# A change to a kernel

A Trainium2 kernel in raw Bass. Each change is traced through the code before it is run; then its result is given, and at the end why.

## The inputs

From the reference program:

~~~python
D_MODEL = 1024
BATCH = 1
SEQ = 512
DEPTH = 2
GRID_W = 64
CTX_LEN = 256
HEAD_DIM = 64
ROPE_THETA = 10000.0
EPS = 1e-6
Q_BLOCK = 128
A_Q_HEADS = 8
A_KV_HEADS = 2
A_WIDTH = A_Q_HEADS * HEAD_DIM
A_KV_WIDTH = A_KV_HEADS * HEAD_DIM
B_WIDTH = D_MODEL // 2
B_WINDOWS = (2, 4, 8, 16)
B_GROUPS = len(B_WINDOWS)
B_GROUP_W = B_WIDTH // B_GROUPS
EVEN_IN = A_WIDTH + 2 * A_KV_WIDTH + B_WIDTH
EVEN_MIX = A_WIDTH + B_WIDTH
C_Q_HEADS = 16
C_KV_HEADS = 4
C_WIDTH = C_Q_HEADS * HEAD_DIM
C_KV_WIDTH = C_KV_HEADS * HEAD_DIM
ODD_IN = C_WIDTH + 2 * C_KV_WIDTH
WINDOW = 128
N_SIDE = WINDOW // Q_BLOCK
BAND_BLOCKS = 2 * N_SIDE + 1
BAND_LEN = BAND_BLOCKS * Q_BLOCK
FFN_HIDDEN = int(math.ceil(8 * D_MODEL / 3 / 256)) * 256
N_EVEN = (DEPTH + 1) // 2
N_ODD = DEPTH // 2
NORM_EPS = 1e-6
A_HEADS = 8
A_NOPE = 64
A_ROPE = 32
A_KV_RANK = 128
A_V_DIM = 64
A_SCALE = (A_NOPE + A_ROPE) ** -0.5
IDX_HEADS = 8
IDX_DIM = 64
TOPK_MAX = 256
B_HEADS = 4
B_QK_DIM = 64
C_HEADS = 16
def setup_inputs(seed=0):
    out = dict(first_inputs(seed))
    for name, value in second_inputs(seed + 1).items():
        if name != "x":
            out[name + "_2"] = value
    return out
def setup_inputs(seed=0):
    import zlib
    import numpy as np
    out = dict(_drawn_inputs(seed))
    spreads = {}
    factors = {'g_pre_mix': 2.685,
     'we_q_gain': 8.0,
     'we_k_gain': 8.0,
     'wo_sink': 64.0,
     'norm_mix_2': 6.447,
     'norm_ffn_2': 6.014,
     'norm_final_2': 8.096,
     'ev_kv_gain_2': 8.0,
     'ev_lambda_2': 7.579,
     'ev_subln_2': 8.0,
     'od_cmp_pe_2': 4.639}
    for name, (base, spread) in spreads.items():
        noise = np.random.default_rng([zlib.crc32(name.encode()), seed]).standard_normal(out[name].shape)
        drawn = base * np.exp(spread * noise) if base else spread * noise
        out[name] = __import__('jax').numpy.asarray(drawn.astype(out[name].dtype))
    for name, factor in factors.items():
        out[name] = (out[name] * factor).astype(out[name].dtype)
    return out
~~~

## The kernel

This version passes the check below. Parts that the changes do not touch are left out, as marked.

~~~python
import math
from contextlib import ExitStack, contextmanager
import numpy as np
import concourse.bass as bass
from concourse import mybir
F32 = mybir.dt.float32
F32R = mybir.dt.float32r
BF16 = mybir.dt.bfloat16
ALU = mybir.AluOpType
ACT = mybir.ActivationFunctionType
AX = mybir.AxisListType
P = 128
D = 1024
DC = D // P
SEQ = 512
CTX = 256
TOK = SEQ + CTX
QT = SEQ // P
HD = 64
# ... lines 20 to 40 left out
    def __init__(self, eng, sem):
        self.eng, self.sem, self.n, self.i, self.per, self.base = eng, sem, 0, None, 0, 0
# ... lines 43 to 65 left out
        self.sems = {}
        self.counted = []
        self.slab_count = 0
        self.side_in = 0
# ... lines 70 to 77 left out
    def reserve(self, name, n):
        self.sem(name)
        if name not in self.counted:
            self.counted.append(name)
            self.total[name] = 1
        base = self.total[name]
        self.total[name] = base + n
        return base
# ... lines 86 to 90 left out
    def at(self, name, shape, dt, offset):
        return self.nc.alloc_sbuf_tensor_at(name, shape, dt, offset=self.base0 + offset)
# ... lines 93 to 95 left out
    def __init__(self, kit):
        self.kit = kit
        self.prev = self.next = None
        kit.stages.append(self)
    def sync(self, sp):
        pass
    def tensor(self, pe):
        pass
    def vector(self, dve, chain):
        pass
    def scalar(self, act, chain):
        pass
# ... lines 108 to 110 left out
    def __init__(self, kit):
        super().__init__(kit)
        kit.reserve("w_lo_ready", 2)
        kit.reserve("slab_mm", 2)
        kit.reserve("psum_free0", 1)
        kit.reserve("psum_free1", 1)
        kit.reserve("o_free", 2)
# ... lines 118 to 123 left out
    def __init__(self, kit, cols, shift, groups, hi, lo, twice=False):
        self.kit, self.cols, self.shift, self.groups, self.hi, self.lo, self.twice = kit, cols, shift, groups, hi, lo, twice
        self.T = groups[-1][1]
        self.shift_at = (SEQ, TOK + 2) if twice else (self.T,)
        self.b = {n: kit.reserve(n, c) for n, c in (("pre_hi", DC), ("pre_lo", DC), ("mean_ready", 1), ("r_ready", 1))}
# ... lines 129 to 146 left out
        at = slice(c, c + 1) if isinstance(c, int) else bass.ds(c, 1)
# ... lines 148 to 152 left out
        at = slice(c, c + 1) if isinstance(c, int) else bass.ds(c, 1)
# ... lines 154 to 163 left out
    def __init__(self, kit, w, cols_in, x_in, consts_in, rest_in, masks):
        super().__init__(kit)
        self.w, self.cols_in, self.x_in, self.consts_in, self.rest_in, self.masks = w, cols_in, x_in, consts_in, rest_in, masks
        for name in ("cols_in", "x_in", "consts_in", "rest_in", "silu_0", "silu_c", "mod_mm", "mod_row", "mod_turn", "mod_done", "x_sq", "x_acc"):
            kit.sem(name)
        for c in range(DC):
            kit.sem(f"mod_in{c}")
        self.pre = Pre(kit, kit.scale_mix[:, 0], kit.shift_mix[:, 0], X_CTX, kit.h_hi, kit.h_lo)
# ... lines 172 to 175 left out
        for dst, src in self.cols_in:
            sp.dma_start(dst, src).then_inc(k.sems["cols_in"], 16)
        chunk(0)
        for dst, src in self.x_in:
# ... lines 180 to 182 left out
        for dst, src in self.consts_in:
# ... lines 184 to 187 left out
        for dst, src in self.rest_in:
# ... lines 189 to 255 left out
def modulated(k, dve, l, name, groups):
    part = ("shift_mix", "scale_mix", "gate_mix", "shift_ffn", "scale_ffn", "gate_ffn").index(name)
    gain = (None, 0, 1, None, 2, 3)[part]
    dst = (k.shift_mix, k.scale_mix, k.gate_mix, k.shift_ffn, k.scale_ffn, k.gate_ffn)[part]
# ... lines 260 to 268 left out
class ModRows:
    def __init__(self, kit, w, first, count, per, groups, parts, gated=False):
        self.kit, self.w, self.first, self.per, self.groups, self.parts = kit, w, first, per, groups, parts
# ... lines 272 to 281 left out
    def load(self, act, m, i, e):
# ... lines 283 to 288 left out
    def sums(self, dve, m, i, e):
# ... lines 290 to 301 left out
    def finish(self, dve, chain):
        k = self.kit
        at = slice(self.first, self.first + self.turns * self.per)
# ... lines 305 to 309 left out
def spread_columns(pe, k, out, cols, g, width):
    n = P // g
    for i in range(width // P):
        for e in range(g):
            ins = pe.matmul(out[e * n:(e + 1) * n, i * P:(i + 1) * P], cols[:, i * g + e:i * g + e + 1].to_broadcast([P, n]), k.ident[:], start=True, stop=True)
    return ins
# ... lines 316 to 319 left out
def means(pe, k, bank, squares, T, start=True, stop=True):
    for g, (t0, t1) in enumerate(((0, SEQ), (SEQ, T))[:1 + (T > SEQ)]):
        ins = pe.matmul(k.ps[:, bank + g, 0:t1 - t0], k.ones[:], squares[:, t0:t1], start=start, stop=stop, skip_group_check=True)
    return ins
def inverse_root(act, chain, k, out, mean):
    chain.link(act.activation(out, mean, ACT.Ln, bias=k.eps[:, 0:1]))
    return act.activation(out, out, ACT.Exp, scale=-0.5)
class Gate(Stage):
    def __init__(self, kit, groups, cols, norm_cols, shift, hi, lo, twice=False):
        super().__init__(kit)
        self.groups, self.cols, self.T = groups, cols, groups[-1][1]
        kit.stages[-2].feed(self)
        self.b = {n: kit.reserve(n, c) for n, c in (("y_mean", 1), ("y_rstd", 1), ("gate_t", DC), ("gate_x", DC), ("sq_ready", DC), ("sq_used", DC - 1))}
        self.pre = Pre(kit, norm_cols, shift, groups, hi, lo, twice)
# ... lines 334 to 369 left out
    def __init__(self, kit, src, cols, dst):
        super().__init__(kit)
        self.src, self.cols, self.dst, self.T = src, cols, dst, SEQ
        kit.stages[-2].feed(self)
        self.b = {n: kit.reserve(n, 1) for n in ("y_mean", "y_rstd")}
    def scalar(self, act, chain):
        k, r = self.kit, flat(self.kit.ps[:, 6:8])[:, :self.T]
        act.wait_ge(k.sems["y_mean"], self.b["y_mean"] + 1)
        inverse_root(act, chain, k, r, r).then_inc(k.sems["y_rstd"], 1)
    def vector(self, dve, chain):
        k, b, T = self.kit, self.b, self.T
        r = flat(k.ps[:, 6:8])
        dve.wait_ge(k.sems["y_rstd"], b["y_rstd"] + 1)
        for c in range(DC):
            dve.scalar_tensor_tensor(self.dst[:, c], self.src[:, c, 0:T], self.cols[:, 0, c:c + 1], r[:, 0:T], ALU.mult, ALU.mult)
class Linear(Stage):
    def __init__(self, kit, w, hi, lo, groups, mode, dst=None, segs=None, rows=None, norm=None, post=None, tiles=None, close=False, latent=()):
        super().__init__(kit)
        self.rows, self.norm, self.post = rows, norm, post
# ... lines 389 to 392 left out
        self.w, self.hi, self.lo, self.mode, self.dst = w, hi, lo, mode, dst
# ... lines 394 to 403 left out
        self.b_lo = kit.reserve("w_lo_ready", M)
# ... lines 405 to 430 left out
    def square(self, act, m, e):
        k, T = self.kit, self.T
        act.activation(k.f_sq[:, e % 2, :T].unsqueeze(1), self.tile(m), ACT.Square, scale=D ** -0.5).then_inc(k.sems["sq_ready"], 1)
# ... lines 434 to 456 left out
    def sync(self, sp):
        k = self.kit
        def load(m, i, e):
# ... lines 460 to 470 left out
    def high(self, act, m, i, e):
        k, s = self.kit, self.slot(e)
        act.wait_ge(k.sems[f"raw_in{s}"], self.turn(i, e) * 16 + 16)
        act.wait_ge(k.sems["slab_mm"], m + (self.b_mm - 1))
        act.activation(k.w_hi[:, s, 0:self.KT * P], k.w_raw[:, s, 0:self.KT * P], ACT.Copy).then_inc(k.sems["w_hi_ready"], 1)
    def first_high(self, act):
        self.high(act, 0, 0, 0)
        self.high(act, 1, 0, 1)
    def empty(self, eng, scale, m, e, last=False):
        k, s, T = self.kit, self.slot(e), self.T
        eng.wait_ge(k.sems["slab_mm"], m + (self.b_mm + 1))
        dst, src = self.tile(m), self.main(s).unsqueeze(1)
        tokens = self.tokens
        if self.norm:
            r = k.n_r[:, :T].unsqueeze(1)
            if self.latent and m in self.latent:
                tokens, two = X_ONLY, lambda ap: ap.rearrange("p (a b) -> p a b", a=2)
                dst, src, r = dst[:, :, 0:SEQ], k.ps[:, 2 * s:2 * s + 2, 0:SEQ // 2], two(k.n_r[:, 0:SEQ])
# ... lines 489 to 526 left out
        k, rows = self.kit, self.rows
# ... lines 528 to 598 left out
    def low(self, pool, m, i, e):
        k, s = self.kit, self.slot(e)
        pool.wait_ge(k.sems["w_hi_ready"], m + (self.b_hi + 1))
        ins = pool.tensor_tensor(k.w_lo[:, s, 0:self.KT * P], k.w_raw[:, s, 0:self.KT * P], k.w_hi[:, s, 0:self.KT * P].bitcast(F32), ALU.subtract)
        ins.then_inc(k.sems["w_lo_ready"], 1)
# ... lines 604 to 621 left out
    def two(self, pe, order):
        k, left, begun, low = self.kit, [sum(1 for x in order if isinstance(x, tuple) and x[0] == e) for e in range(2)], set(), set()
# ... lines 624 to 652 left out
    def products(self, pe):
        k = self.kit
        def tile(m, i, e, parts=None, wait=lambda part, c: None):
# ... lines 656 to 659 left out
            for g, (t0, t1) in enumerate(self.columns(m) if self.latent else self.groups):
                low = g > 0
                for n, (part, c) in enumerate(parts):
                    w, h = ((k.w_hi, self.hi), (k.w_hi, self.lo), (k.w_lo, self.hi))[part]
                    if part == 2 and not low:
                        pe.wait_ge(k.sems["w_lo_ready"], m + (self.b_lo + 1))
                        low = True
# ... lines 667 to 677 left out
        if isinstance(a, Split):
            def wait(part, c):
                if c in a.chunks and part == 0:
                    pe.wait_ge(k.sems["split_hi"], a.b + a.chunks.index(c) + 1)
                if c in a.chunks and part == 1:
                    pe.wait_ge(k.sems["split_lo"], a.b_lo + a.chunks.index(c) + 1)
# ... lines 684 to 699 left out
        if a and a.post:
            def sums():
                pe.wait_ge(k.sems["sq_used"], a.b_sum + a.M)
                means(pe, k, 4, k.n_acc, self.T).then_inc(k.sems["mean_ready"], 1)
# ... lines 704 to 720 left out
    def vector(self, dve, chain):
# ... lines 722 to 724 left out
        if self.mode == "gated":
            r = self.like(k.n_r)
            gate, up = self.slot(0), self.slot(1)
# ... lines 728 to 760 left out
        for m0, m1, scale in self.segs:
# ... lines 762 to 782 left out
class Rope(Stage):
    def __init__(self, kit, t, m0, m1, rot, table, hi=None, lo=None, lo0=0, T=SEQ):
# ... lines 785 to 792 left out
    def turns(self, eng, body, chain=None, per=0):
# ... lines 794 to 800 left out
    def at(self, m, first=None):
        first = self.m0 if first is None else first
        return bass.ds(m + first, 1) if not isinstance(m, int) else slice(first + m, first + m + 1)
# ... lines 804 to 806 left out
    def tensor(self, pe):
        k = self.kit
        def body(m, e):
            self.before(pe, "rot_sum", self.b_a, m, 2)
            pe.matmul(k.ps[:, e % 2, :], self.rot, self.t[:, self.at(m), 0:SEQ], start=True, stop=True).then_inc(k.sems["rot_mm"], 1)
        self.turns(pe, body)
# ... lines 813 to 829 left out
    def vector(self, dve, chain):
        k, T = self.kit, self.T
        def low(m, e):
            dve.wait_ge(k.sems["rot_hi"], m + (self.b_h + 1))
            dve.tensor_tensor(self.lo[:, self.at(m, self.lo0), 0:T], k.rot_q[:, e % 2, 0:T].unsqueeze(1), self.hi[:, self.at(m), 0:T].bitcast(F32),
                              ALU.subtract).then_inc(k.sems["rot_done"], 1)
# ... lines 836 to 862 left out
class RopeBeside:
# ... lines 864 to 866 left out
        self.kit, self.linear, self.half, self.table, self.rot_c, self.swapped = kit, linear, half, table, rot_c, swapped
# ... lines 868 to 875 left out
    def at(self, s):
        for n, tile in enumerate(self.tiles):
            if tile["slab"] == s:
                return n
        return None
    def count(self, name, n):
        return self.kit.sems[name], self.b[name] + n
    def split_no(self, n):
        return sum("lo" in tile for tile in self.tiles[:n + 1])
    def bank(self, n):
        return self.kit.ps[:, self.BANKS[n % len(self.BANKS)], :]
# ... lines 887 to 901 left out
    def tensor(self, pe, m):
        pass
# ... lines 904 to 912 left out
        S = self.kit.sems
# ... lines 914 to 951 left out
    def __init__(self, kit, linear, half, table, rot_c, swapped, tiles, first_v, v_tok, keys):
        super().__init__(kit, linear, half, table, rot_c, swapped, tiles)
        self.first_v, self.v_tok, self.keys = first_v, v_tok, keys
        self.b_keys = kit.reserve("keys_moved", 2)
        self.b_turned, self.b_tok = kit.reserve("v_turned", 4), kit.reserve("v_tok_in", 4)
# ... lines 957 to 972 left out
    def scalar(self, act, chain, m):
        super().scalar(act, chain, m)
        if self.copy(m):
            g, a, b = self.copy(m)
            act.wait_ge(*self.count("rot_hi", 2))
            act.activation(self.keys[g][64 * b:64 * b + 64, a, 0, :], self.tiles[g]["hi"][64 * a:64 * a + 64, :].bitcast(F32), ACT.Copy)
# ... lines 979 to 1000 left out
class CompressBeside(RopeBeside):
    BANKS = (4, 5)
    GATES, MAIN, SMALL = slice(0, 192), slice(192, 320), slice(320, 384)
    SCORES, TURNED, OUT, PAIRS, FIRST = 2, 3, 6, 8, 12
# ... lines 1005 to 1048 left out
        k, S = self.kit, self.kit.sems
# ... lines 1050 to 1070 left out
        k, S = self.kit, self.kit.sems
# ... lines 1072 to 1124 left out
    def scalar(self, act, chain, m):
        super().scalar(act, chain, m)
        k, S = self.kit, self.kit.sems
# ... lines 1128 to 1140 left out
        if m in (10, 11):
# ... lines 1142 to 1145 left out
            act.activation(k.gel[:, :, 0:CMP_N], self.bank7(self.MAIN).rearrange("p (g n) -> p g n", n=32)[:, :, 0:CMP_N], ACT.Gelu_apprx_tanh,
                           bias=k.pe_term[:, kind:kind + 1]).then_inc(S["comp_gel"], 1)
# ... lines 1148 to 1153 left out
        k, S = self.kit, self.kit.sems
# ... lines 1155 to 1188 left out
class ModBeside:
    def __init__(self, kit, linear, w, turns, loads, others=(), last=False):
        self.kit, self.linear, self.w, self.turns, self.loads, self.others, self.last = kit, linear, w, turns, loads, others, last
        self.made = set()
        linear.attach(self)
        for name in ("wide_in0", "wide_in1", "wide_used", "wide_row", "wide_turn"):
            kit.sem(name)
    def tensor(self, pe, m):
        k, S, n = self.kit, self.kit.sems, self.turns.get(m)
        if n is not None and n not in self.made:
# ... lines 1199 to 1210 left out
        k, S = self.kit, self.kit.sems
# ... lines 1212 to 1223 left out
    def vector(self, dve, chain, m):
        pass
    def finish(self, dve, chain):
# ... lines 1227 to 1233 left out
class FrontBeside:
    N, VALUES, HALVES = 5, 5, ((0, 0), (1, 1), (0, 1))
    def __init__(self, kit, first, linear, wide, rot, table, hi, lo, v_tok, keys, loads):
        self.kit, self.linear, self.wide, self.rot, self.table, self.hi, self.lo, self.v_tok = kit, linear, wide, rot, table, hi, lo, v_tok
        self.first, self.keys, self.loads = first, keys, loads
        kit.sem("side_in")
# ... lines 1240 to 1244 left out
    def count(self, name, n):
        return self.kit.sems[name], self.b[name] + n
# ... lines 1247 to 1250 left out
    def at(self, n):
        return self.linear.order[n]
    def cols(self, n):
        return slice(12 * (n % 2), 12 * (n % 2) + 12)
    def sums(self, q=0, width=12):
        return self.kit.ps[:, 5, CTX + q:CTX + q + width]
    def spread(self):
        return flat(self.kit.ps[:, 4:6])[:, :TOK]
    def tensor(self, pe, m):
        k, S = self.kit, self.kit.sems
# ... lines 1261 to 1292 left out
        k, S = self.kit, self.kit.sems
# ... lines 1294 to 1333 left out
    def vector(self, dve, chain, m):
        k, S = self.kit, self.kit.sems
# ... lines 1336 to 1345 left out
        if 0 <= n < self.N:
            gain, r = k.qk_gain[:, 2:3] if n == 0 else k.qk_gain[:, 0:1], self.spread()
# ... lines 1348 to 1371 left out
class LatentBeside(RopeBeside):
    BANKS = (6, 7)
    PAIRS, ROUNDS, LATENT, NOPE, VALUES = 4 * QT, TOPK // 8, 6, 8, 22
    def __init__(self, kit, linear, half, table, rot_c, swapped, tiles, loaded, w_uk):
        super().__init__(kit, linear, half, table, rot_c, swapped, tiles)
        self.loaded, self.w_uk = loaded, w_uk
        self.b_uk = kit.dma_count("uk_in", 1)
        self.b2 = {name: kit.reserve(name, n) for name, n in (
            ("iw_turned", 1), ("iw_in", 1), ("idx_mm", self.PAIRS), ("idx_relu", self.PAIRS), ("idx_acc", self.PAIRS),
            ("ckv_sq", 1), ("ckv_mean", 1), ("ckv_r", 1), ("ckv_n", 1), ("ckv_turned", 1), ("ckv_tok", 1),
            ("lat_mm", 4), ("lat_in", 4), ("vb_turned", 4), ("vb_in", 4), ("lam_dots", 1), ("lam_exp", 1))}
# ... lines 1383 to 1390 left out
        k, S = self.kit, self.kit.sems
# ... lines 1392 to 1442 left out
        k, S = self.kit, self.kit.sems
# ... lines 1444 to 1468 left out
    def gpsimd(self, pool, m):
        if m == 2:
            pool.wait_ge(self.kit.sems["side_in"], self.loaded)
        super().gpsimd(pool, m)
    def vector(self, dve, chain, m):
        k, S = self.kit, self.kit.sems
        if m == 0:
            dve.wait_ge(S["side_in"], self.loaded)
# ... lines 1477 to 1532 left out
class Transposes(Stage):
    def __init__(self, kit, batches):
        super().__init__(kit)
        self.batches = batches
        self.b_t = kit.reserve("tp_ready", len(batches))
        self.b_f = kit.reserve("tp_free", len(batches))
        self.b_h = kit.reserve("tp_hi", sum(1 for b in batches if b[3]))
    def bank(self, n):
        return 2 + n % 4
# ... lines 1542 to 1550 left out
    def scalar(self, act, chain):
        k, h = self.kit, 0
        for n, (_, parts, _, high) in enumerate(self.batches):
            if high:
                act.wait_ge(k.sems["tp_ready"], self.b_t + n + 1)
                high(act, k.ps[0:parts, self.bank(n), :]).then_inc(k.sems["tp_hi"], 1)
    def vector(self, dve, chain):
        k, h = self.kit, 0
        for n, (_, parts, out, high) in enumerate(self.batches):
# ... lines 1560 to 1564 left out
            out(dve, k.ps[0:parts, self.bank(n), :]).then_inc(k.sems["tp_free"], 1)
class Attend(Stage):
    def __init__(self, kit, J, batches, scores, tiles, slots, pv, prepare, marks, finish, pt, spread=False, sink=None, unroll=False, queries=None, meanwhile=None):
        super().__init__(kit)
        self.pt, self.unroll, self.meanwhile = pt, unroll or J <= 2, meanwhile
# ... lines 1570 to 1573 left out
        self.J, self.batches, self.scores = J, batches, scores
        self.tiles, self.slots, self.pv, self.prepare, self.marks, self.finish = tiles, slots, pv, prepare, marks, finish
        self.spread, self.sink = spread, sink
# ... lines 1577 to 1586 left out
    def turns(self, eng, body, chain=None, per=0):
# ... lines 1588 to 1598 left out
    def steps(self, eng, unit, batch, chain=None, per=0):
# ... lines 1600 to 1626 left out
    def gpsimd(self, pool, chain):
# ... lines 1628 to 1638 left out
        def turn(j, last):
            for n in range(self.B):
# ... lines 1641 to 1644 left out
                if self.meanwhile:
                    pool.wait_ge(k.sems["q_staged"], self.b_q + 4 * self.B * self.J if last else (j + 1) * (4 * self.B) + (self.b_q + 4 * n + 4))
# ... lines 1647 to 1652 left out
    def tensor(self, pe):
        k, S = self.kit, self.kit.sems
        def qk(j, u):
# ... lines 1656 to 1658 left out
            self.scores(pe, self.sc(u, 1024 if self.wide else 512), j, a, qi).then_inc(S["scores_ready"], 1)
# ... lines 1660 to 1695 left out
    def vector(self, dve, chain):
        k, S = self.kit, self.kit.sems
# ... lines 1698 to 1706 left out
        def prepare(j, u):
# ... lines 1708 to 1730 left out
        def output(j, n, i):
            if i == self.Z:
                done = "spread_ready" if self.spread else "pv_ready"
                dve.wait_ge(S[done], self.gb(j, n, done, 1))
                self.finish(dve, chain, k.ps[:, 6 + n % 2, :], j, n).then_inc(S["o_free"], 1)
# ... lines 1736 to 1743 left out
    def scalar(self, act, chain):
        k, S = self.kit, self.kit.sems
# ... lines 1746 to 1754 left out
        def unit(j, u, there):
# ... lines 1756 to 1758 left out
            if tr and nt > na:
                s0 = self.slots(n, qi)
                act.wait_ge(S["tr_b"], self.gt(j, u, "tr_b", 1))
                act.activation(self.turned(n, a, s0 + na, s0 + nt, i), k.ps[:, 5, 0:(nt - na) * P].rearrange("p (t c) -> p t c", c=P), ACT.Copy).then_inc(S["pt_b"], 1)
# ... lines 1763 to 1768 left out
        def output(j, n, i):
            if i == self.Z - 1 and self.spread:
                act.wait_ge(S["pv_ready"], self.gb(j, n, "pv_ready", 1))
                act.wait_ge(S["o_free"], self.gb(j, n, "o_free"))
                act.activation(k.spread[:], k.ps[:, 6 + n % 2, 256:512], ACT.Copy).then_inc(S["spread_ready"], 1)
        exp(0, 0)
# ... lines 1775 to 1783 stand in the diff
            ("tr_a", 0 if one else self.N), ("pt_a", 0 if one else self.N), ("tr_b", self.N), ("pt_b", self.N),
            ("pv_ready", self.B), ("spread_ready", self.B if spread else 0), ("o_free", self.B),
            ("part_ready", self.B if adds else 0), ("part_used", self.B if adds else 0))}
    def count(self, name, n):
        return self.kit.sems[name], self.b[name] + n
# ... lines 1789 to 1793 left out
        at = 8 * (p // QT % 2) + 2 * (p % QT)
# ... lines 1795 to 1798 left out
    def bank(self, p, a):
        return 4 + (p % 2 if self.one else a)
    def out(self, b):
        return self.kit.ps[:, 6 + b % 2, :]
    def tensor(self, pe):
        k, S = self.kit, self.kit.sems
        def qk(p):
            self.scores(pe, self.slot(p), p // QT, p % QT).then_inc(S["scores_ready"], 1)
# ... lines 1807 to 1818 left out
        def output(b):
# ... lines 1820 to 1826 left out
            self.pv(pe, self.out(b), b).then_inc(S["pv_ready"], 1)
# ... lines 1828 to 1839 left out
    def vector(self, dve, chain):
        k, S = self.kit, self.kit.sems
# ... lines 1842 to 1844 left out
        def take(b):
            dve.wait_ge(*self.count("spread_ready" if self.spread else "pv_ready", b + 1))
            if self.adds and b >= 2:
                dve.wait_ge(*self.count("part_used", b - 1))
            self.finish(dve, self.out(b), b).then_inc(S["o_free"], 1)
# ... lines 1850 to 1854 left out
        for p in range(self.N + 1):
            if p < self.N:
                dve.wait_ge(*self.count("probs_ready", p + 1))
                chain.link(dve.reciprocal(self.rinv(p), k.rowsum[:, p % 2, :]))
                self.prepare(dve, chain, self.rinv(p), self.probs(p), p // QT, p % QT).then_inc(S["prepared"], 1)
# ... lines 1860 to 1868 left out
    def scalar(self, act, chain):
        k, S = self.kit, self.kit.sems
        def exp(p):
            act.wait_ge(*self.count("neg_max", p + 1))
            for a in range(2):
                ins = act.activation(self.probs(p)[:, a], self.slot(p)[:, a], ACT.Exp, bias=k.nm[:, 2 * (p % 2) + a, 0:1], accum_out=k.rowsum[:, p % 2, a:a + 1])
            ins.then_inc(S["probs_ready"], 1)
        def spread(b):
            act.wait_ge(*self.count("pv_ready", b + 1))
# ... lines 1878 to 1883 stand in the diff
                exp(p + 1)
            n = p - 1
            if self.spread and n >= 3 and n % 2 == 1:
                spread((n - 3) // 2)
            if n >= 0:
                act.wait_ge(*self.count("tr_b", n + 1))
                act.activation(self.turned(n, 0 if self.one else 1), k.ps[:, self.bank(n, 1), 0:(n % QT + 1) * P].rearrange("p (t c) -> p t c", c=P), ACT.Copy).then_inc(S["pt_b"], 1)
        if self.spread:
            spread(self.B - 1)
    def gpsimd(self, pool, chain):
        if not self.adds:
            return
        for b in range(self.B):
            pool.wait_ge(*self.count("part_ready", b + 1))
            self.adds(pool, b).then_inc(self.kit.sems["part_used"], 1)
class Load(Stage):
    def __init__(self, kit, loads, wait=True):
        super().__init__(kit)
        self.wait = wait
        self.loads = loads
        self.b = kit.side_in
        kit.side_in += 16 * len(loads)
        kit.sem("side_in")
    def scalar(self, act, chain):
        for dst, src in self.loads:
            act.dma_start(dst, src).then_inc(self.kit.sems["side_in"], 16)
        if self.wait:
            act.wait_ge(self.kit.sems["side_in"], self.b + 16 * len(self.loads))
class Scale(Stage):
    def __init__(self, kit, steps):
        super().__init__(kit)
        self.steps = steps
    def vector(self, dve, chain):
        self.steps(dve, chain)
class HeadNorm(Stage):
    def __init__(self, kit, tiles, n, T):
        super().__init__(kit)
        self.tiles, self.n, self.T, self.g = tiles, n, T, P // n
        self.block = kit.block2[:, 0:P:HD] if n == HD else kit.ones[:, 0:1]
        c = len(tiles)
        self.b = {s: kit.reserve(s, m) for s, m in (("hn_sq", c), ("hn_sum", c), ("hn_std", 1), ("hn_rstd", 1), ("hn_spread", c), ("hn_done", c))}
    def col(self, i, q):
        at = (i * (self.T // P) + q) * self.g
        return slice(at, at + self.g)
    def scalar(self, act, chain):
        k, S, T = self.kit, self.kit.sems, self.T
        for i, (t, _) in enumerate(self.tiles):
            if i >= 2:
                act.wait_ge(S["hn_sum"], self.b["hn_sum"] + i - 1)
            act.activation(k.hn_sq[:, i % 2, :T], t, ACT.Square).then_inc(S["hn_sq"], 1)
        act.wait_ge(S["hn_sum"], self.b["hn_sum"] + len(self.tiles))
        n = self.col(len(self.tiles), 0).start
        act.activation(k.hn_col[:, 0:n], k.ps[:, 0, 0:n], ACT.Sqrt, bias=k.eps[:, 0:1], scale=1.0 / self.n).then_inc(S["hn_std"], 1)
    def tensor(self, pe):
        k, S, T = self.kit, self.kit.sems, self.T
        for i in range(len(self.tiles)):
            pe.wait_ge(S["hn_sq"], self.b["hn_sq"] + i + 1)
            for q in range(T // P):
                ins = pe.matmul(k.ps[:, 0, self.col(i, q)], k.hn_sq[:, i % 2, q * P:(q + 1) * P], self.block, start=True, stop=True)
            ins.then_inc(S["hn_sum"], 1)
        pe.wait_ge(S["hn_rstd"], self.b["hn_rstd"] + 1)
        for i in range(len(self.tiles)):
            if i >= 2:
                pe.wait_ge(S["hn_done"], self.b["hn_done"] + i - 1)
            spread_columns(pe, k, self.spread(i), k.hn_rcol[:, self.col(i, 0).start:self.col(i + 1, 0).start], self.g, T).then_inc(S["hn_spread"], 1)
    def spread(self, i):
        return flat(self.kit.ps[:, 2 + 2 * (i % 2):4 + 2 * (i % 2)])
    def vector(self, dve, chain):
        k, S, T = self.kit, self.kit.sems, self.T
        n = self.col(len(self.tiles), 0).start
        dve.wait_ge(S["hn_std"], self.b["hn_std"] + 1)
        dve.reciprocal(k.hn_rcol[:, 0:n], k.hn_col[:, 0:n]).then_inc(S["hn_rstd"], 1)
        for i, (t, gain) in enumerate(self.tiles):
            dve.wait_ge(S["hn_spread"], self.b["hn_spread"] + i + 1)
            dve.scalar_tensor_tensor(t, t, gain, self.spread(i)[:, :T], ALU.mult, ALU.mult).then_inc(S["hn_done"], 1)
class Products(Stage):
    def __init__(self, kit, jobs):
        super().__init__(kit)
        self.jobs = jobs
        self.b_m = kit.reserve("job_mm", len(jobs))
        self.b_f = kit.reserve("job_free", len(jobs))
        self.b_h = kit.reserve("job_hi", sum(1 for j in jobs if j[2]))
    def tensor(self, pe):
        k, S = self.kit, self.kit.sems
        for n, (mms, out, high) in enumerate(self.jobs):
# ... lines 1969 to 1972 left out
            last.then_inc(S["job_mm"], 1)
    def scalar(self, act, chain):
        k, S = self.kit, self.kit.sems
        for n, (_, out, high) in enumerate(self.jobs):
            if high:
                act.wait_ge(S["job_mm"], self.b_m + n + 1)
                high(act, k.ps[:, 2 * (n % 2):2 * (n % 2) + 2]).then_inc(S["job_hi"], 1)
    def vector(self, dve, chain):
        k, S, h = self.kit, self.kit.sems, 0
        for n, (_, out, high) in enumerate(self.jobs):
            dve.wait_ge(S["job_mm"], self.b_m + n + 1)
# ... lines 1984 to 1987 left out
def window_means(k, u, loads):
    def part(pool, chain, g, n):
        if g == 0 and n == 0:
            pool.wait_ge(k.sems["side_in"], loads)
# ... lines 1992 to 1998 left out
        src, step, at = 0, 1, 0
        while step < w:
            dst = 1 + at % 2
# ... lines 2002 to 2008 left out
class Split(Stage):
    def __init__(self, kit, tiles, in_place=False, chunks=()):
        super().__init__(kit)
        self.chunks = list(chunks)
        self.tiles, self.in_place = tiles, in_place
        self.b = kit.reserve("split_hi", len(tiles))
        self.b_lo = kit.reserve("split_lo", len(tiles))
    def scalar(self, act, chain):
        k, S = self.kit, self.kit.sems
        for n, (src, hi, lo) in enumerate(self.tiles):
            if n == 1 and self.next:
                self.next.first_high(act)
            if n >= 2 and self.in_place:
                act.wait_ge(S["split_lo"], self.b_lo + n - 1)
            if self.in_place:
                chain.link(act.activation(k.split_t[:, n % 2, :], src, ACT.Copy))
                src = k.split_t[:, n % 2, :]
            act.activation(hi, src, ACT.Copy).then_inc(S["split_hi"], 1)
    def gpsimd(self, pool, chain):
        if self.next:
            self.next.first_low(pool)
    def vector(self, dve, chain):
        k, S = self.kit, self.kit.sems
# ... lines 2032 to 2037 stand in the diff
        self.out, self.src = out, src
        kit.sem("stored")
    def scalar(self, act, chain):
        act.dma_start(self.out, self.src).then_inc(self.kit.sems["stored"], 16)
        act.wait_ge(self.kit.sems["stored"], 16)
class Step(Stage):
    def __init__(self, kit, act_part):
        super().__init__(kit)
        self.act_part = act_part
    def scalar(self, act, chain):
        self.act_part(act, chain)
def memory(kit):
    H, A, Y, TMP, W, C = 24576, 73984, 123136, 147712, 160000, 184576
    k, at = kit, kit.at
# ... lines 2052 to 2054 left out
    k.ha = (at("ha_hi", [P, DC, SEQ], F32R, H), at("ha_lo", [P, DC, SEQ], F32R, H + 16384))
# ... lines 2056 to 2074 left out
    k.qkv2, k.qkv2_hi = at("qkv2", [P, 26, SEQ], F32, A), at("qkv2_hi", [P, 26, SEQ], F32R, A)
# ... lines 2076 to 2080 left out
    k.pt_one = at("pt_one", [P, 2, 1, 4, 256], F32, H + 12288)
    k.parts = at("parts", [P, 2, 256], F32, H + 28672)
    k.spread = at("spread", [P, 256], F32, H + 30720)
# ... lines 2084 to 2088 left out
    k.hn_sq = at("hn_sq", [P, 2, TOK], F32, H)
# ... lines 2090 to 2096 left out
    k.w_pool = at("w_pool", [P, 4, P], F32, A + 77184)
    k.v_tok0 = at("v_tok0", [P, 6, P], F32, A + 79232)
    k.lo_1 = at("lo_1", [P, 8, SEQ], F32R, A + 36864)
    k.lo_k1 = at("lo_k1", [P, 2, TOK], F32R, A + 53248)
    k.v_tok = at("v_tok", [P, 6, 256], F32, A + 75776)
    k.lo_2 = at("lo_2", [P, 8, SEQ], F32R, A + 53248)
    k.qlat = at("qlat", [P, 8, SEQ], F32, H + 32768)
# ... lines 2104 to 2110 stand in the diff
    k.swapped2 = at("swapped2", [P, 2, SEQ], F32, A + 77824)
    k.rot_c1 = at("rot_c1", [P, 2, SEQ], F32, A + 65536)
    k.hi_k1 = at("hi_k1", [P, 2, TOK], F32R, A + 59392)
    k.rot_c3 = at("rot_c3", [P, 2, SEQ], F32, A + 67584)
    k.vs_tok = at("vs_tok", [P, QT, 256], F32, A + 71680)
    k.vw_tok = at("vw_tok", [P, QT, 256], F32, A + 75776)
# ... lines 2117 to 2126 left out
    k.ident, k.ones, k.rot_a, k.rot_b, k.block2 = (small(n, [P, P]) for n in ("ident", "ones", "rot_a", "rot_b", "block2"))
# ... lines 2128 to 2132 left out
    k.hn_col, k.hn_rcol = small("hn_col", [P, 64]), small("hn_rcol", [P, 64])
    k.eps = small("eps", [P, 1])
# ... lines 2135 to 2145 left out
    k.kv_gain, k.subln = small("kv_gain", [P, 1]), small("subln", [P, 2])
# ... lines 2147 to 2151 left out
    k.c_c = at("c_c", [P, D], F32, c[0])
    k.c_s, k.c_pt = at("c_s", [P, 2, 256], F32, c[0]), at("c_pt", [64, SEQ], F32, c[0] + 2048)
    k.chosen = small("chosen", [P, QT, SEQ], BF16)
    k.o_t = at("o_t", [P, 8, SEQ], F32, c[0])
# ... lines 2156 to 2161 stand in the diff
    k.w_uk = at("w_uk", [P, 4, P], F32, c[0] + 14336)
    k.wide_ring, k.mean = at("wide_ring", [P, 2, 16 * P], F32, c[0]), at("mean", [P, 4, TOK], F32, c[0])
    k.inv_cnt = k.mean
    k.mod_row = small("mod_row", [P, 2, 2, D])
# ... lines 2166 to 2179 left out
def split_out(k, h, chunk, cols, scale=None):
    T, (h_hi, h_lo) = cols, h
    s = scale if scale is not None else 1.0
    def high(act, psum):
        return act.activation(h_hi[:, chunk, T[0]:T[1]], psum, ACT.Copy, scale=s)
    def low(dve, psum):
        hi = h_hi[:, chunk, T[0]:T[1]].bitcast(F32)
        if scale is None:
            return dve.tensor_tensor(h_lo[:, chunk, T[0]:T[1]], psum, hi, ALU.subtract)
        return dve.scalar_tensor_tensor(h_lo[:, chunk, T[0]:T[1]], psum, scale, hi, ALU.mult, ALU.subtract)
    return high, low
def plan(k, d):
# ... lines 2192 to 2203 left out
    def rows(first, count, per, groups, parts, gated=False):
# ... lines 2205 to 2227 left out
    def pair_pv(v, terms, pt, units):
        def pv(pe, o, j, n):
# ... lines 2230 to 2237 left out
    def times_spread(dst):
        def finish(dve, chain, o, j, n):
# ... lines 2240 to 2245 left out
    in_ha = lambda c: (k.ha[0][:, c, :], k.ha[1][:, c, :])
# ... lines 2247 to 2271 left out
    def pool_job(g):
        def mms(pe, ps):
            for i, (t0, t1) in enumerate(X_CTX):
                yield pe.matmul(ps[:, i, 0:t1 - t0], k.w_pool[:, g, :], k.mean[:, g, t0:t1], start=True, stop=True)
        high, low = split_out(k, (k.h_hi, k.h_lo), 4 + g, (0, TOK), k.pool_scale[:, g:g + 1])
# ... lines 2277 to 2317 left out
    Load(k, [(k.table[:, 0], d["table64"]), (k.table[:, 1], d["table32"])], wait=False)
# ... lines 2319 to 2363 left out
    def prepare_diff(dve, chain, rinv, probs, j, qi):
        chain.mark(dve.tensor_tensor(k.rg[:, qi % 2, 0:1], rinv[:, 1:2], k.lam_s[:, 5:6], ALU.mult))
        chain.link(dve.tensor_scalar(probs[:, 0], probs[:, 0], rinv[:, 0:1], None, ALU.mult))
        return dve.scalar_tensor_tensor(probs[:, 1], probs[:, 1], k.rg[:, qi % 2, 0:1], probs[:, 0], ALU.mult, ALU.add)
    def diff_pv(pe, o, b):
        j, n = b // 2, b % 2
        for i, (slot, t, c0, c1) in enumerate(causal_terms(n)):
# ... lines 2371 to 2384 stand in the diff
    ffn(2, X_ONLY, k.hb, pre, post=odd)
    od_in = Linear(k, d["od_in"], *k.ha, X_ONLY, "copy", k.qkv2, [(0, 5, 1.0), (5, 9, HD ** -0.5), (9, 21, 1.0)], norm=odd, tiles=OD_TILES, close=True)
    keys_at = ((12, 8), (13, 9), (16, 10), (17, 11))
    CompressBeside(k, od_in, 32, k.table[:, 0], k.rot_c3, k.table[:, 1],
                   [{"slab": m} for m in range(2)]
                   + [{"slab": 5 + n, "hi": k.qkv2_hi[:, hi, :], "lo": k.lo_3[:, lo, :]} for n, (hi, lo) in enumerate(keys_at)]
                   + [{"slab": 9 + m, "plain": k.qkv2[:, m, :], "hi": k.q_hi[:, m, :], "lo": k.lo_3[:, m, :]} for m in range(8)],
# ... lines 2392 to 2413 left out
    def add_part(pool, b):
        kind, grp, j = turns3[b // 2]
        dst = k.o_t[:, 4 * grp + j, 256 * (b % 2):256 * (b % 2) + 256]
        return pool.tensor_tensor(dst, dst, k.parts[:, b % 2, :], ALU.add)
    PairAttend(k, len(turns3), scores3, pv3, gated, lambda dve, o, b: dve.tensor_tensor(k.parts[:, b % 2, :], o[:, 0:256], k.spread[:], ALU.mult),
               k.pt_pair, spread=True, adds=add_part)
    Split(k, [(k.o_t[:, m, :], *in_ha(m)) for m in range(8)], chunks=range(8))
    pre = Pre(k, k.gains2[:, 3], None, X_ONLY, *k.hb)
    Linear(k, d["od_out"], *k.ha, X_ONLY, "add", k.x, post=pre)
# ... lines 2423 to 2436 stand in the diff
        memory(k)
        k.ps = ctx.enter_context(nc.psum_tensor("ps", [P, 8, 512], F32))
        plan(k, d)
        names = ("pe", "act", "dve", "pool")
        done = {n: k.sem("met_" + n) for n in names}
# ... lines 2442 to 2596 left out
~~~

## The check

Each version is built for the chip and then run in the instruction-level simulator with its race detector on. The run must end, and the outputs must be finite and agree with the reference within bounds. A version can fail by a data race, a semaphore race, a deadlock, NaN or inf, wrong values, a read of memory that it has not written, or a refusal by the build. The simulator fills memory that was never written with NaN and refuses most reads of bytes that still belong to an earlier tile.

## Change 1, to the kernel above

~~~diff
--- before.py
+++ after.py
@@ -1775,9 +1775,11 @@
         exp(0, 1)
         self.steps(act, unit, output)
 class PairAttend(Stage):
-    def __init__(self, kit, J, scores, pv, prepare, finish, pt, one=False, spread=False, adds=None):
+    def __init__(self, kit, J, scores, pv, prepare, finish, pt, one=False, spread=False, adds=None, load=None):
         super().__init__(kit)
-        self.spread = spread
+        self.spread, self.load = spread, load
+        if load:
+            kit.side_in += 16
         self.J, self.N, self.B, self.scores, self.pv, self.prepare, self.finish, self.pt, self.one, self.adds = J, J * QT, J * 2, scores, pv, prepare, finish, pt, one, adds
         self.b = {s: kit.reserve(s, c) for s, c in (
             ("scores_ready", self.N), ("neg_max", self.N), ("probs_ready", self.N), ("prepared", self.N),
@@ -1878,6 +1880,8 @@
             if b >= 1:
                 act.wait_ge(*self.count("o_free", b))
             act.activation(k.spread[:], self.out(b)[:, 256:512], ACT.Copy).then_inc(S["spread_ready"], 1)
+        if self.load:
+            act.dma_start(*self.load).then_inc(S["side_in"], 16)
         exp(0)
         for p in range(self.N + 1):
             if p + 1 < self.N:
@@ -2032,6 +2036,86 @@
         for n, (src, hi, lo) in enumerate(self.tiles):
             dve.wait_ge(S["split_hi"], self.b + n + 1)
             dve.tensor_tensor(lo, k.split_t[:, n % 2, :] if self.in_place else src, hi.bitcast(F32), ALU.subtract).then_inc(S["split_lo"], 1)
+class HeadsOut(Split):
+    SUMS, OUT = 1, 4
+    def __init__(self, kit, up, w_in, normed, gain, loads):
+        super().__init__(kit, up + normed, chunks=range(len(up) + len(normed)))
+        self.up, self.w_in, self.normed, self.gain, self.loads = up, w_in, normed, gain, loads
+        kit.side_in += 16 * len(loads)
+        c = len(normed)
+        self.b_up = kit.reserve("job_mm", len(up))
+        self.h = {s: kit.reserve(s, m) for s, m in (("hn_sq", c), ("hn_sum", c), ("hn_std", 1), ("hn_rstd", 1), ("hn_spread", c), ("hn_done", c))}
+    def count(self, name, n):
+        return self.kit.sems[name], self.h[name] + n
+    def bank(self, i):
+        return self.kit.ps[:, self.OUT + i, :]
+    def sums(self, i):
+        return self.kit.ps[:, self.SUMS, i * QT:(i + 1) * QT]
+    def tensor(self, pe):
+        k, S = self.kit, self.kit.sems
+        def up(c):
+            for h in (2 * c, 2 * c + 1):
+                ins = pe.matmul(self.bank(c)[64 * (h % 2):64 * (h % 2) + 64, :], k.w_uv[:, h, :], self.up[c][0][:, h % 2, :], start=True, stop=True)
+            ins.then_inc(S["job_mm"], 1)
+        def square_sums(i):
+            pe.wait_ge(*self.count("hn_sq", i + 1))
+            for q in range(QT):
+                ins = pe.matmul(self.sums(i)[:, q:q + 1], k.hn_sq[:, i % 2, q * P:(q + 1) * P], k.ones[:, 0:1], start=True, stop=True)
+            ins.then_inc(S["hn_sum"], 1)
+        pe.wait_ge(S["side_in"], self.w_in)
+        for i in range(3):
+            up(i)
+            square_sums(i)
+        square_sums(3)
+        up(3)
+        pe.wait_ge(*self.count("hn_rstd", 1))
+        for i in range(4):
+            pe.wait_ge(S["split_lo"], self.b_lo + i + 1)
+            spread_columns(pe, k, self.bank(i), k.hn_rcol[:, i * QT:(i + 1) * QT], 1, SEQ).then_inc(S["hn_spread"], 1)
+    def scalar(self, act, chain):
+        k, S = self.kit, self.kit.sems
+        def square(i):
+            if i >= 2:
+                act.wait_ge(*self.count("hn_sum", i - 1))
+            act.activation(k.hn_sq[:, i % 2, :SEQ], self.normed[i][0], ACT.Square).then_inc(S["hn_sq"], 1)
+        def up_high(c):
+            act.wait_ge(S["job_mm"], self.b_up + c + 1)
+            act.activation(self.up[c][1], self.bank(c), ACT.Copy).then_inc(S["split_hi"], 1)
+        square(0)
+        square(1)
+        up_high(0)
+        square(2)
+        up_high(1)
+        square(3)
+        act.wait_ge(*self.count("hn_sum", 4))
+        act.activation(k.hn_col[:, 0:4 * QT], k.ps[:, self.SUMS, 0:4 * QT], ACT.Sqrt, bias=k.eps[:, 0:1], scale=1.0 / P).then_inc(S["hn_std"], 1)
+        up_high(2)
+        up_high(3)
+        for dst, src in self.loads:
+            act.dma_start(dst, src).then_inc(S["side_in"], 16)
+        self.next.first_high(act)
+        for i in range(4):
+            act.wait_ge(*self.count("hn_done", i + 1))
+            act.activation(self.normed[i][1], self.normed[i][0], ACT.Copy).then_inc(S["split_hi"], 1)
+    def vector(self, dve, chain):
+        k, S = self.kit, self.kit.sems
+        def low(n, src, tile):
+            dve.wait_ge(S["split_hi"], self.b + n + 1)
+            dve.tensor_tensor(tile[2], src, tile[1].bitcast(F32), ALU.subtract).then_inc(S["split_lo"], 1)
+        def norm(i):
+            dve.wait_ge(*self.count("hn_spread", i + 1))
+            dve.scalar_tensor_tensor(self.normed[i][0], self.normed[i][0], self.gain, self.bank(i), ALU.mult, ALU.mult).then_inc(S["hn_done"], 1)
+        low(0, self.bank(0), self.up[0])
+        low(1, self.bank(1), self.up[1])
+        dve.wait_ge(*self.count("hn_std", 1))
+        dve.reciprocal(k.hn_rcol[:, 0:4 * QT], k.hn_col[:, 0:4 * QT]).then_inc(S["hn_rstd"], 1)
+        low(2, self.bank(2), self.up[2])
+        low(3, self.bank(3), self.up[3])
+        norm(0)
+        for i in range(4):
+            if i < 3:
+                norm(i + 1)
+            low(4 + i, self.normed[i][0], self.normed[i])
 class Store(Stage):
     def __init__(self, kit, out, src):
         super().__init__(kit)
@@ -2104,7 +2188,6 @@
     k.iscore = at("iscore", [P, QT, SEQ], F32, A + 69632)
     k.ckv_tok = at("ckv_tok", [P, QT, P], F32, A + 2 * 4 * SEQ)
     k.ckv_s = at("ckv_s", [P, SEQ], F32, A + 3 * 4 * SEQ)
-    k.w_uv = at("w_uv", [P, 8, HD], F32, A + 53248)
     k.lo_3 = at("lo_3", [P, 12, SEQ], F32R, A + 43008)
     k.qs = at("qs", [P, 2, SEQ], F32R, A + 67584)
     k.swapped1 = at("swapped1", [P, 2, SEQ], F32, A + 71680)
@@ -2156,6 +2239,7 @@
     k.keys = [at(f"keys{n}", [P, 2, 2, TOK], F32R, o) for n, o in enumerate((c[0] + 4096, W + 8192))]
     k.o_1 = [at(f"o_1{n}", [P, 1, SEQ], F32, o + 2048 * n) for n, o in enumerate((c[0], c[0], A + 67584, A + 67584, *[c[0] - 4096] * 4))]
     k.w1k, k.w1v = (at(n, [P, CMP_LEN // 2, P], F32, c[0] + o) for n, o in (("w1k", 0), ("w1v", 8192)))
+    k.w_uv = at("w_uv", [P, 8, HD], F32, c[0])
     k.rel = at("rel", [P, 2, 2, SEQ], F32, c[0])
     k.rot_c2 = at("rot_c2", [P, 2, SEQ], F32, c[0] + 8192)
     k.ckv_sq = at("ckv_sq", [P, SEQ], F32, c[0] + 12288)
@@ -2371,14 +2455,10 @@
             ins = pe.matmul(o[:, c0:c1], k.qkv2[:, 22 + j, t * P:(t + 1) * P], k.pt_one[:, b % 2, 0, slot, c0:c1], start=(i == 0), stop=True, skip_group_check=True)
         return ins
     PairAttend(k, 4, lambda pe, s, j, qi: paired_scores(pe, s, qi, k.qkv2_hi[:, 14 + j, :], k.lo_2[:, j, :], k.qkv2_hi[:, 18 + j, :], k.lo_2[:, 4 + j, :]),
-               diff_pv, prepare_diff, lambda dve, o, b: dve.tensor_copy(k.qkv2[:, 14 + b // 2, 256 * (b % 2):256 * (b % 2) + 256], o[:, 0:256]), k.pt_one, one=True)
-    Load(k, [(k.w_uv[:], d["w_uv"])], wait=False)
-    uv_in = k.side_in
-    HeadNorm(k, [(k.qkv2[:, 14 + m, :], k.subln[:, 1:2]) for m in range(4)], P, SEQ)
-    Products(k, [uv_job(k, c, uv_in) for c in range(4)])
-    Load(k, [(k.w1k[:], d["w1k"]), (k.w1v[:], d["w1v"])], wait=False)
+               diff_pv, prepare_diff, lambda dve, o, b: dve.tensor_copy(k.qkv2[:, 14 + b // 2, 256 * (b % 2):256 * (b % 2) + 256], o[:, 0:256]), k.pt_one, one=True, load=(k.w_uv[:], d["w_uv"]))
+    HeadsOut(k, [(k.qkv2[:, 4 + 2 * c:6 + 2 * c, :], *in_ha(c)) for c in range(4)], k.side_in,
+             [(k.qkv2[:, 14 + m, :], *in_ha(4 + m)) for m in range(4)], k.subln[:, 1:2], [(k.w1k[:], d["w1k"]), (k.w1v[:], d["w1v"])])
     w1_in = k.side_in
-    Split(k, [(k.qkv2[:, 14 + m, :], *in_ha(4 + m)) for m in range(4)], chunks=range(4, 8))
     pre = Pre(k, k.gains2[:, 2], None, X_ONLY, *k.hb)
     Linear(k, d["ev_out"], *k.ha, X_ONLY, "add", k.x, post=pre)
     odd = Pre(k, k.gains2[:, 1], None, X_ONLY, *k.ha)
@@ -2423,14 +2503,6 @@
     ffn(3, X_ONLY, k.hb, pre)
     Norm(k, k.x, k.gains2[:, 4], k.final)
     Store(k, d["out"], k.final[:])
-def uv_job(k, c, w_in):
-    def mms(pe, ps):
-        pe.wait_ge(k.sems["side_in"], w_in)
-        for h in (2 * c, 2 * c + 1):
-            rows = slice(64 * (h % 2), 64 * (h % 2) + 64)
-            yield pe.matmul(ps[rows, 0, :], k.w_uv[:, h, :], k.qkv2[:, 4 + h, :], start=True, stop=True)
-    high, low = split_out(k, k.ha, c, (0, SEQ))
-    return mms, lambda dve, chain, ps: low(dve, ps[:, 0, :]), lambda act, ps: high(act, ps[:, 0, :])
 def build(nc, d):
     with ExitStack() as ctx:
         k = Kit(nc, ctx)
~~~

### Trace

1. Hunks in order.
   - `PairAttend.__init__` gains `load`, with `kit.side_in += 16`.
   - `PairAttend.scalar` issues that DMA on the ScalarE queue ahead of `exp(0)`, incrementing `side_in`.
   - New class `HeadsOut(Split)`: PSUM bank 1 (sums) and banks 4 to 7; semaphores `job_mm`, `hn_*`, `split_hi`, `split_lo`, `side_in`; buffers `hn_sq`, `hn_col`, `hn_rcol`, `w_uv`, `qkv2` 4..11 and 14..17, `ha` chunks 0..7.
   - `memory`: `w_uv` moves from A + 53248 to `c[0]`.
   - `plan`: Load, HeadNorm, Products, Load and Split are replaced by the `load=` argument and `HeadsOut`.
   - `uv_job` is deleted.

2. The early `w_uv` load. `at("w_uv", [P, 8, HD], F32, c[0])` takes 8·64·4 = 2048 bytes at `c[0]`. Other printed tenants there are `rel`, `w1k`, `o_t`, `c_c`, `wide_ring` and `mean`. The diff attention's printed operands are `qkv2`, `lo_2`, `pt_one` (H + 12288) and small tiles, none at `c[0]`. Whether an earlier stage still reads `c[0]` depends on the stage boundary, whose code (after line 2442, with the `met_` semaphores) is left out. The old `HeadNorm.scalar` squares `qkv2[:, 14 + m]` with no wait on the DVE finish that wrote it, so the passing version must get that order from the boundary. No fault is shown here.

3. The old address, A + 53248, is the first byte of `lo_2`, which `paired_scores` reads during this attention. A load this early would have overwritten it, so the move is needed, and it avoids that.

4. `side_in` count. `self.w_in` is evaluated as `k.side_in` after `PairAttend` added 16, and before `HeadsOut.__init__` adds its 32. PE waits for that full total, and no later load can be issued until `up_high(3)`, which needs PE past that wait. The two `w1` loads come after, and `w1_in = k.side_in` includes them. Counts agree.

5. Does the `w1k` load overwrite `w_uv` too soon? `w1k` covers `c[0]` to `c[0] + 8192`. It is issued after `up_high(3)`, whose `act.wait_ge(S["job_mm"], self.b_up + c + 1)` with c = 3 asks for four increments. The fourth sits on the last `up(3)` matmul, and the Trainium skill's tensor engine page has matmuls completing in program order. All reads of `w_uv` are over.

6. Deadlock by hand.
   - PE: up0, sums0 (hn_sq 1), up1, sums1 (hn_sq 2), up2, sums2 (hn_sq 3), sums3 (hn_sq 4), up3, then hn_rstd.
   - ACT: square0, square1, up_high0 (job_mm 1), square2 (hn_sum 1), up_high1 (job_mm 2), square3 (hn_sum 2), Sqrt (hn_sum 4), up_high2 (job_mm 3), up_high3 (job_mm 4).
   - DVE: low0, low1 (split_hi 1, 2), reciprocal (hn_std), low2, low3 (split_hi 3, 4), norm0 (hn_spread 1).
   - PE then needs split_lo 1, which DVE gives after low0; the tail goes norm0, norm1, low4 and so on, with ACT's copies on `hn_done`.

   Every wait has a producer that comes earlier in some order. No cycle is visible.

7. PSUM. Bank 4 + i is written by `up(i)`, read by ACT then DVE `low(i)`, and rewritten by `spread_columns` after `split_lo` i + 1. `norm(i)` reads it after `hn_spread`. The `low(0)` read by DVE follows `split_hi` 1, which ACT posts when its own read completes. Bank 1 is read by Sqrt after `hn_sum` 4. Each engine pair is ordered.

8. SBUF: `hn_sq` beside `ha`. In the old sequence HeadNorm was one stage and Products, which writes `ha` chunks 0..3, a later one. Merging them makes both live at once. Do they share bytes?
   - `k.hn_sq = at("hn_sq", [P, 2, TOK], F32, H)`: slot 0 at H, slot 1 at H + 768·4 = H + 3072; only 512 columns, 2048 bytes, are used of each.
   - `k.ha = (at("ha_hi", [P, DC, SEQ], F32R, H), ...)`: chunk c at H + 2048·c.

   So slot 0 is H..H + 2048, exactly `ha_hi` chunk 0. Slot 1 is H + 3072..H + 5120, the upper half of chunk 1 and the lower half of chunk 2. Neither address is altered by the diff, and `in_ha(0)` is `k.ha[0][:, 0, :]`.

9. First trip with that overlap. ACT: `square(0)` fills H..H + 2048 and posts hn_sq 1. `up_high(0)` waits only for job_mm 1, then writes `ha_hi` chunk 0 over the same bytes. PE posts job_mm 1 at the end of `up(0)` and only then runs `square_sums(0)`, whose four matmuls read `k.hn_sq[:, 0, ...]`. Is there any wait of ACT on hn_sum 1 before `up_high(0)`? No: the first is in `square(2)` (`if i >= 2`), one place later. PE's read and ACT's write of H..H + 2048 are unordered.

10. Further trips.
    - `square(2)` waits for hn_sum 1 and writes H..H + 2048, destroying the `ha_hi` chunk 0 just stored. DVE `low(0)` reads `tile[1]`, those same bytes, after split_hi 1; ACT waits for no split_lo before `square(2)`. This is a second unordered pair.
    - `up_high(1)` writes H + 2048..H + 4096 over half of slot 1. It waits for job_mm 2, posted before `square_sums(1)` reads slot 1: the same race. `square(3)` then rewrites H + 3072..H + 5120, spoiling chunk 1's upper half.
    - `up_high(2)` comes after hn_sum 4, so it is safe.

11. Consequence on values. On any timing, chunk 0 of `ha_hi` ends as the square of `qkv2[:, 16]`, and half of chunk 1 as squares of `qkv2[:, 17]`. Nothing rewrites them before `ev_out` reads `*k.ha`. The bytes are finite, so values would be wrong as well.

12. Remaining places. Matmuls into partitions 64..127 keep the old `uv_job` form; `Split`'s `b`, `b_lo` and `chunks` exist for the following Linear, and the eight hi and lo increments come in chunk order.

13. Weighing. The unordered PE read against ACT write at H comes in the first trip, on every schedule, and the race detector should name it. The lost chunks would give wrong values only by the end. The forecast is a data race, with wrong values as the alternative.

Verdict before the run: it fails with a data race (chance of passing: 3 in 100).

### Result

The version failed with a data race.

~~~text
RaceCondition: Single-core race (core 0)
WRITE(ha_hi_52) without proper synchronization with prior op READ(hn_sq_90) which is PE instruction #10187, but this WRITE is only synchronized with PE instructions through #10186.
Prior Instruction I-8579 :  PE Matmult wait:S[hn_sq]>=2 out=[dt.float32@ps_set+512:[[4096, 128], [1, 1]]] in=[dt.float32@ones_122_set:[[128, 128], [1, 1]], dt.float32@hn_sq_90_set:[[1536, 128], [1, 128]]] start_tensor_calc=True stop_tensor_calc=True tile_size=(128, 128) tile_position=(0, 0) 
Current Instruction I-14934 : ACT Activation wait:S[job_mm]>=6 out=[dt.float32r@ha_hi_52_set:[[4096, 128], [1, 512]]] in=[dt.float32@ps_set+2048:[[4096, 128], [1, 512]], 0, 1, 0] func=ActivationFunctionType.Copy  update:S[split_hi]++1
~~~

## Trying a fix

Step 9 found it: the ACT Copy from `ps_set+2048` into `ha_hi_52`, after `S[job_mm]>=6`, races PE's `hn_sq_90` read, instruction #10187. Step 10 lists the sibling overlaps. The squares need bytes outside `ha`; `lo_2` is dead here and already hosted the old `w_uv`.

~~~diff
--- before.py
+++ after.py
@@ -2061,5 +2061,5 @@
             pe.wait_ge(*self.count("hn_sq", i + 1))
             for q in range(QT):
-                ins = pe.matmul(self.sums(i)[:, q:q + 1], k.hn_sq[:, i % 2, q * P:(q + 1) * P], k.ones[:, 0:1], start=True, stop=True)
+                ins = pe.matmul(self.sums(i)[:, q:q + 1], k.out_sq[:, i % 2, q * P:(q + 1) * P], k.ones[:, 0:1], start=True, stop=True)
             ins.then_inc(S["hn_sum"], 1)
         pe.wait_ge(S["side_in"], self.w_in)
@@ -2078,5 +2078,5 @@
             if i >= 2:
                 act.wait_ge(*self.count("hn_sum", i - 1))
-            act.activation(k.hn_sq[:, i % 2, :SEQ], self.normed[i][0], ACT.Square).then_inc(S["hn_sq"], 1)
+            act.activation(k.out_sq[:, i % 2, :SEQ], self.normed[i][0], ACT.Square).then_inc(S["hn_sq"], 1)
         def up_high(c):
             act.wait_ge(S["job_mm"], self.b_up + c + 1)
@@ -2185,4 +2185,5 @@
     k.v_tok = at("v_tok", [P, 6, 256], F32, A + 75776)
     k.lo_2 = at("lo_2", [P, 8, SEQ], F32R, A + 53248)
+    k.out_sq = at("out_sq", [P, 2, SEQ], F32, A + 53248)
     k.qlat = at("qlat", [P, 8, SEQ], F32, H + 32768)
     k.iscore = at("iscore", [P, QT, SEQ], F32, A + 69632)
~~~

`out_sq` takes 4096 bytes inside `lo_2`'s 16384, above `qkv2` and clear of every `ha` chunk, so both the PE read and the later squares leave `ha_hi` alone. Reuse of each slot still waits on `hn_sum`; no semaphore count changes. The risk is a left-out tenant of those bytes, or a stage boundary that does not order ACT after the attention's reads of `lo_2`. A second fault hidden by the first is also possible, but success is more likely. Chance of passing: 86 in 100.

The patched version passed the check.

The patched version passed, though it was not run on a chip. The move cures the overlap: the squares no longer share bytes with `ha`. No wait is added, and the early load and the merged stages stay. "already hosted the old `w_uv`" covers only the first 2048 of the 4096 bytes. For the rest the try relied on `lo_2` being dead, as its printed uses suggest; the run shows no conflict there.

## Why change 1 failed

The rule, from the message: a write must be ordered after an earlier read of the same bytes.

The old code was protected by order: `HeadNorm.scalar` waited for every `hn_sum` before the `Products` stage wrote `ha`. `HeadsOut` keeps no such wait ahead of `up_high(0)`.

A chip could be harmed (not run): the Trainium skill calls unsynchronised access to one memory a real hazard, and `square(2)` overwrites chunk 0 after `up_high(0)` in ACT's own order.

The trace in hindsight. The forecast was right. Step 9 decided it, naming the very pair in the message.

Step 2 is inexact: "Other printed tenants there are `rel`, `w1k`, `o_t`, `c_c`, `wide_ring` and `mean`" omits `mod_row` and the first `o_1` tile, also placed at `c[0]`, and wrongly lists `c_c`, which is placed before `chosen` moves `c[0]` on. The verdict does not rest on it. Step 2 also leans on the left-out stage boundary; the patched version keeps the early load into `c[0]` and passes, so that doubt is settled for the checker.

The further faults of step 10 and the overwritten bytes of step 11 follow from the code but were not run. Step 11 concludes too much in "values would be wrong as well", and step 13 does so again in "The lost chunks would give wrong values": on a chip that depends on timing, since a `low(0)` that reads chunk 0 after `square(2)` has written it stores the source less those squares, and the two parts still add up to about the source; in the check the simulator refuses most reads of bytes that belong to another tile. The patched version has none of these faults, since the squares left H.

To carry over. When stages that ran one after another are merged, list the byte ranges of every scratch buffer and output now live together, and for each overlap find what orders the last read before the new write.
